# A change to a kernel

A Trainium2 kernel in raw Bass for eight cores. Each change is traced through the code before it is run; then its result is given, and at the end why.

## The inputs

From the reference program:

~~~python
D_MODEL = 1024
BATCH = 8
SEQ = 2048
DEPTH = 1
DEC_BATCH = 128
DEC_SEQ = 8
S5_WIDTH = D_MODEL // 2
S5_GROUP = 16
S5_GROUPS = S5_WIDTH // S5_GROUP
S5_STATE = 64
GM_WIDTH = D_MODEL // 2
GM_HEADS = 8
GM_HEAD_DIM = GM_WIDTH // GM_HEADS
CHUNK = 128
D_FF = ((8 * D_MODEL // 3 + 127) // 128) * 128
CONV_W = 3
IN_COLS = S5_WIDTH + 2 * GM_WIDTH + 2 * D_MODEL
EPS = 1e-6
def setup_inputs(seed: int = 0) -> dict:
    key = jax.random.key(seed)
    ks = jax.random.split(key, 40)
    f32 = jnp.float32
    def nrm(k, shape, scale):
        return jax.random.normal(k, shape, f32) * scale
    n_idx = jnp.arange(S5_STATE, dtype=f32)
    return {
        'x_prompt': nrm(ks[0], (BATCH, SEQ, D_MODEL), 1.0),
        'x_sample': nrm(ks[1], (DEC_BATCH, DEC_SEQ, D_MODEL), 1.0),
        'c_prompt': nrm(ks[2], (BATCH, D_MODEL), 1.0),
        'c_sample': nrm(ks[3], (DEC_BATCH, D_MODEL), 1.0),
        'state_ssm_re': nrm(ks[4], (DEPTH, DEC_BATCH, S5_GROUPS, S5_STATE), 0.5),
        'state_ssm_im': nrm(ks[5], (DEPTH, DEC_BATCH, S5_GROUPS, S5_STATE), 0.5),
        'state_ffn_conv': nrm(ks[6], (DEPTH, DEC_BATCH, CONV_W - 1, 2 * D_FF), 1.0),
        'norm1_g': 1.0 + nrm(ks[7], (DEPTH, D_MODEL), 0.02),
        'norm2_g': 1.0 + nrm(ks[8], (DEPTH, D_MODEL), 0.02),
        'w_ada': nrm(ks[9], (DEPTH, D_MODEL, 6 * D_MODEL), 0.3 * D_MODEL ** -0.5),
        'b_ada': nrm(ks[10], (DEPTH, 6 * D_MODEL), 0.02),
        'w_in': nrm(ks[11], (DEPTH, D_MODEL, IN_COLS), D_MODEL ** -0.5),
        's5_a_re': -0.5 + nrm(ks[12], (DEPTH, S5_GROUPS, S5_STATE), 0.01),
        's5_a_im': jnp.pi * n_idx + nrm(ks[13], (DEPTH, S5_GROUPS, S5_STATE), 0.01),
        's5_log_dt': jax.random.uniform(ks[14], (DEPTH, S5_GROUPS), f32, math.log(1e-3), math.log(1e-1)),
        's5_b_re': nrm(ks[15], (DEPTH, S5_GROUPS, S5_STATE, S5_GROUP), (2.0 * S5_GROUP) ** -0.5),
        's5_b_im': nrm(ks[16], (DEPTH, S5_GROUPS, S5_STATE, S5_GROUP), (2.0 * S5_GROUP) ** -0.5),
        's5_c_re': nrm(ks[17], (DEPTH, S5_GROUPS, S5_GROUP, S5_STATE), (2.0 * S5_STATE) ** -0.5),
        's5_c_im': nrm(ks[18], (DEPTH, S5_GROUPS, S5_GROUP, S5_STATE), (2.0 * S5_STATE) ** -0.5),
        's5_d': nrm(ks[19], (DEPTH, S5_GROUPS, S5_GROUP), 0.5),
        'w_s5_glu': nrm(ks[20], (DEPTH, S5_WIDTH, 2 * D_MODEL), S5_WIDTH ** -0.5),
        'b_s5_glu': nrm(ks[21], (DEPTH, 2 * D_MODEL), 0.02),
        'gm_ln_g': 1.0 + nrm(ks[22], (DEPTH, GM_WIDTH), 0.02),
        'gm_ln_b': nrm(ks[23], (DEPTH, GM_WIDTH), 0.02),
        'gm_w_sp': nrm(ks[24], (DEPTH, GM_HEADS, CHUNK, CHUNK), CHUNK ** -0.5),
        'gm_b_sp': 1.0 + nrm(ks[25], (DEPTH, GM_HEADS, CHUNK), 0.02),
        'w_gm_out': nrm(ks[26], (DEPTH, GM_WIDTH, D_MODEL), GM_WIDTH ** -0.5),
        'w_out': nrm(ks[27], (DEPTH, D_MODEL, D_MODEL), D_MODEL ** -0.5),
        'w_up': nrm(ks[28], (DEPTH, D_MODEL, 2 * D_FF), D_MODEL ** -0.5),
        'w_conv': nrm(ks[29], (DEPTH, CONV_W, 2 * D_FF), CONV_W ** -0.5),
        'b_conv': nrm(ks[30], (DEPTH, 2 * D_FF), 0.02),
        'w_down': nrm(ks[31], (DEPTH, D_FF, D_MODEL), D_FF ** -0.5),
        'final_g': 1.0 + nrm(ks[32], (D_MODEL,), 0.02),
    }
~~~

## The kernel

This version passes the check below. Parts that the changes do not touch are left out, as marked.

~~~python
import contextlib
import math
import numpy as np
import concourse.bass as bass
import concourse.mybir as mybir
from concourse.bass_utils import run_bass_kernel_spmd
F32 = mybir.dt.float32
BF16 = mybir.dt.bfloat16
I32 = mybir.dt.int32
AF = mybir.ActivationFunctionType
ALU = mybir.AluOpType
NCORES = 8
D = 1024
T = 2176
NT = 17
# ... lines 16 to 39 left out
def stage_front(nc, K):
    pb, pp, ident, hT, uT = K.pb, K.pp, K.ident, K.hT, K.uT
    with contextlib.ExitStack() as ph:
# ... lines 43 to 56 left out
        NX = 8
        xt = [mk("xt%d" % i, [128, D]) for i in range(NX)]
        dg = [mk("dg%d" % i, [128, 128]) for i in range(NX)]
# ... lines 60 to 108 left out
        s_x = [K.sem("a_x_slot%d" % i) for i in range(NX)]
        s_sq, s_sd, s_rc, s_dg = K.sem("a_sumsq"), K.sem("a_std"), K.sem("a_rstd"), K.sem("a_diag")
        s_tr, s_eva, s_evd, s_smp = K.sem("a_turned"), K.sem("a_hT_act"), K.sem("a_hT_dve"), K.sem("a_sample_gained")
        s_ups, s_ua = K.sem("u_psum"), K.sem("u_evict")
        def ss(t):
            return K.rs_all[:, t:t + 1]
# ... lines 115 to 118 left out
        with nc.Block() as block:
            @block.sync
            def _(e):
# ... lines 122 to 126 left out
                for ri, src in enumerate((K.cre, K.cim)):
                    for v in range(2):
                        e.dma_start(out=Cn[ri][:, :, v, :], in_=src.rearrange("(b g) h p -> (g h) b p", b=4)).then_inc(s_C, 16)
                for ri, src in enumerate((K.bre, K.bim)):
# ... lines 131 to 137 left out
                for t in range(NX):
                    e.dma_start(out=xt[t][:], in_=K.x[t * 128:(t + 1) * 128, :]).then_inc(s_x[t], 16)
# ... lines 140 to 143 left out
                for t in range(NX, NT):
                    e.wait_ge(s_tr, 8 * ((t - NX) // 4 + 1))
                    e.dma_start(out=xt[t % NX][:], in_=K.x[t * 128:(t + 1) * 128, :]).then_inc(s_x[t % NX], 16)
# ... lines 147 to 171 left out
            def _(e):
# ... lines 173 to 230 left out
                def turn(b):
                    for k in range(8):
# ... lines 233 to 237 left out
                        for tt in range(4):
# ... lines 239 to 241 left out
                            ins = e.matmul(pb[g % 3][:, tt * 128:(tt + 1) * 128], xt[t % NX][:, k * 128:(k + 1) * 128], dg[t % NX][:], start=True, stop=True)
                        ins.then_inc(s_tr, 1)
                def turn_sample():
# ... lines 245 to 247 left out
                    for k in range(8):
                        ins = e.matmul(pb[k // 4][:, (k % 4) * 128:(k % 4 + 1) * 128], xt[0][:, k * 128:(k + 1) * 128], dg[0][:], start=True, stop=True)
                        if k % 4 == 3:
                            ins.then_inc(s_tr, 1)
# ... lines 252 to 283 left out
            def _(e):
# ... lines 285 to 311 left out
                def square(t):
                    e.wait_ge(s_x[t % NX], 16 * (t // NX + 1))
                    if t:
                        e.wait_ge(s_sq, t)
                    e.activation(K.junk[:], xt[t % NX][:], AF.Square, accum_out=ss(t)).then_inc(s_sq, 1)
                def root(t):
                    e.wait_ge(s_sq, t + 1)
                    e.activation(ss(t), ss(t), AF.Sqrt, scale=1.0 / D, bias=eps[:, 0:1]).then_inc(s_sd, 1)
# ... lines 320 to 326 left out
                def evict(b):
                    for k in range(0, 8, 2):
                        g = 8 * b + k
                        e.wait_ge(s_tr, g + 1)
# ... lines 331 to 378 left out
            def _(e):
# ... lines 380 to 502 left out
                def diag(t):
                    e.wait_ge(s_sd, t + 1)
                    e.reciprocal(ss(t), ss(t)).then_inc(s_rc, 1)
                    if t >= NX:
                        e.wait_ge(s_tr, 8 * ((t - NX) // 4 + 1))
                    e.wait_ge(s_rc, t + 1)
                    e.tensor_scalar(dg[t % NX][:], ident[:], ss(t), None, ALU.mult).then_inc(s_dg, 1)
                def evict(b, k):
                    g = 8 * b + k
                    e.wait_ge(s_tr, g + 1)
# ... lines 513 to 638 left out
                for h in range(2):
                    e.wait_ge(s_tr, 33 + h)
# ... lines 641 to 651 left out
def mod_rows(nc, K, mk, tag, bada, row, wad=None):
# ... lines 653 to 679 left out
def stage_s5(nc, K):
    pb, pp, ident, uT, gy5T, fin_p = K.pb, K.pp, K.ident, K.uT, K.gy5T, K.fin_p
    K.s_wgm = K.sem("g_w_in")
    K.s_out5 = K.sem("s_states_out")
    with contextlib.ExitStack() as ph:
# ... lines 685 to 709 left out
        at = {it: n for n, it in enumerate(ring)}
        upto = [sum(kind != "mod" for kind, _ in ring[:n + 1]) for n in range(len(ring))]
        with nc.Block() as block:
            @block.sync
            def _(e):
# ... lines 715 to 728 left out
                for ri, (dst_s, dst_p) in enumerate(((K.sreo, K.pre), (K.simo, K.pim))):
# ... lines 730 to 732 left out
                for ri, dst_p in enumerate((K.pre, K.pim)):
# ... lines 734 to 960 left out
    K.mw = [[mk("%s%d" % (nm, i), [128, kc, 128], BF16) for i in range(2)] for nm, kc in (("wga", 8), ("wgb", 8), ("wz1", 4), ("wz2", 4), ("wyb", 4))]
    K.s_mw = [K.sem("m_w_slot%d" % i) for i in range(2)]
# ... lines 963 to 971 left out
    K.load_mw = load_mw
def up_weights(nc, K):
    K.NW = 4
    K.wu = [K.gyR[:, i * 2048:(i + 1) * 2048].rearrange("p (k g c) -> p k g c", k=8, g=2) for i in range(K.NW)]
    K.s_wu = [K.sem("f_wup_slot%d" % i) for i in range(K.NW)]
    def load_wu(e, n):
        i = n % 22
        e.dma_start(out=K.wu[n % K.NW][:, :, 0, :], in_=cw(K.wup[:, i * 128:(i + 1) * 128])).then_inc(K.s_wu[n % K.NW], 16)
        e.dma_start(out=K.wu[n % K.NW][:, :, 1, :], in_=cw(K.wup[:, DFF + i * 128:DFF + (i + 1) * 128])).then_inc(K.s_wu[n % K.NW], 16)
    K.load_wu = load_wu
def stage_gm_merge(nc, K):
    pb, ident, hT, ygT, wGM = K.pb, K.ident, K.hT, K.ygT, K.wGM
    gy5Tf, mergedT, bgl, regA, regB = K.gy5Tf, K.mergedT, K.bgl, K.regA, K.regB
    with contextlib.ExitStack() as ph:
        def mk(name, shape, dt=F32):
            return ph.enter_context(nc.sbuf_tensor(name, list(shape), dt))
        gu = [regA[:, o:o + 2048].rearrange("p (a c) -> p a c", a=4) for o in (5632, 7680, 0, 5632)] + [regA[:, 7680:8192].rearrange("p (a c) -> p a c", a=4)]
        vg = [regB[:, 9472:9984]] + [regA[:, 2048 + i * 512:2560 + i * 512] for i in range(7)]
        lng_bc, lnb_bc, stmp_, svt = [regB[:, 4096 + i * 512:4608 + i * 512] for i in range(4)]
        stmp = stmp_.rearrange("p (a c) -> p a c", a=4)
        WmT, WmS = [regB[:, 6144 + i * 512:6656 + i * 512].bitcast(BF16).rearrange("p (h t) -> p h t", h=8) for i in range(2)]
        bm = [regB[:, 7168 + i * 512:7680 + i * 512].rearrange("p (a t) -> p a t", a=4) for i in range(2)]
        vb = [regB[:, 8192 + i * 256:8448 + i * 256].bitcast(BF16) for i in range(4)]
        lnb_b = regB[:, 9216:9472].bitcast(BF16)
        wst = [regB[:, 4096 + i * 1024:5120 + i * 1024].rearrange("p (k c) -> p k c", k=8) for i in range(2)]
        gm_p = regB[:, 8192:9216]
        tA = [mk("tA0", [128, 512]), K.junk[:].bitcast(F32)]
        tB = [regA[:, 8704 + i * 512:9216 + i * 512] for i in range(2)]
# ... lines 1000 to 1011 left out
        wad = [regB[:, i * 2048:(i + 1) * 2048].bitcast(BF16).rearrange("p (k c) -> p k c", k=8) for i in range(2)]
# ... lines 1013 to 1034 left out
        first = {c: min(n for n, it in enumerate(items) if it[0] == c) for c in range(8)}
        last = {c: max(n for n, it in enumerate(items) if it[0] == c) for c in range(8)}
        wout_at = {8 + 4 * c: c for c in range(8)}
        mbank = [4 + t % 4 for t in range(12)] + [5, 6, 7, 5, 6]
        tiles = [list(range(4 * b, min(4 * b + 4, NT))) for b in range(5)]
        with nc.Block() as block:
# ... lines 1041 to 1100 left out
            def _(e):
# ... lines 1102 to 1133 left out
                def merge(n):
# ... lines 1135 to 1165 left out
                    e.wait_ge(s_yg, min(4 * b + 4, NT))
# ... lines 1167 to 1334 left out
                    e.wait_ge(s_zb, 2 * n + 1)
                    e.tensor_tensor(ta[:, 0:tn], ta[:, 0:tn], tb[:, 0:tn], ALU.mult).then_inc(s_zb, 1)
                    e.wait_ge(s_yb, n + 1)
                    e.wait_ge(s_sb, n + 1)
                    e.tensor_tensor(tc[:, 0:tn], pb[4][:, 0:tn], tc[:, 0:tn], ALU.mult).then_inc(s_yc, 1)
                    e.wait_ge(s_zb, 2 * n + 2)
                    e.wait_ge(s_yc, n + 1)
                    if n == 0:
                        e.wait_ge(s_yg, 12)
                        e.wait_ge(s_vb, 12)
                    elif n == first[2]:
                        e.wait_ge(s_yg, 17)
                    e.tensor_tensor(mergedT[:, c, t0:t0 + tn], ta[:, 0:tn], tc[:, 0:tn], ALU.add).then_inc(s_mg, 1)
                    if n in wout_at:
                        c = wout_at[n]
                        ms = slice(c * 128, (c + 1) * 128)
                        e.wait_ge(s_gm, 32)
                        e.wait_ge(s_wst[c % 2], 16 * (c // 2 + 1))
                        e.tensor_tensor(K.wos[:, :, ms], wst[c % 2], gm_p[:, ms].unsqueeze(1).to_broadcast([128, 8, 128]), ALU.mult).then_inc(s_wos, 1)
                e.wait_ge(s_io, 4)
                e.tensor_single_scalar(cau, ti4, 0, ALU.is_ge).then_inc(s_b, 1)
                e.tensor_single_scalar(ti2, ti2, 3, ALU.arith_shift_right).then_inc(s_b, 1)
                e.tensor_single_scalar(E8, ti3, 0, ALU.is_equal).then_inc(s_b, 1)
                e.wait_ge(s_b, 2)
                e.tensor_tensor(bm8, ti1, ti2, ALU.is_equal).then_inc(s_b, 1)
                stats(0, (0, 1))
                e.wait_ge(s_b, 4)
                for g in range(2):
                    w = pb[6 + g].rearrange("p (h t) -> p h t", t=128)
                    e.wait_ge(s_wps, g + 1)
                    e.tensor_tensor(WmT[:, 4 * g:4 * g + 4, :], w, cau.unsqueeze(1).to_broadcast([128, 4, 128]), ALU.mult).then_inc(s_wm, 1)
                    e.tensor_tensor(W8[:, 4 * g:4 * g + 4, :], w[0:8, :, 0:8], cau[0:8, 0:8].unsqueeze(1).to_broadcast([8, 4, 8]), ALU.mult).then_inc(s_wm, 1)
                for g in range(2):
                    e.wait_ge(s_wm, 2 * g + 2)
                    for j in range(4):
                        h = 4 * g + j
                        ins = e.tensor_copy(A1[:, h, :].rearrange("p (n j) -> p n j", j=8), W8[:, h, :].unsqueeze(1).to_broadcast([8, 16, 8]))
                    ins.then_inc(s_a1, 1)
                stats(0, (2, 3))
                for g in range(2):
                    e.wait_ge(s_sps, g + 1)
                    e.tensor_tensor(WmS[:, 4 * g:4 * g + 4, :], pb[6 + g].rearrange("p (h t) -> p h t", t=128), bm8.unsqueeze(1).to_broadcast([128, 4, 128]), ALU.mult).then_inc(s_WS, 1)
                e.wait_ge(s_cb, 16)
                e.tensor_copy(lnb_b, lnb_bc).then_inc(s_lb, 1)
                stats(1, (0, 1))
                e.wait_ge(s_cs, 128)
                e.wait_ge(s_bps, 1)
                e.tensor_tensor(bm[0], pb[6].rearrange("p (a t) -> p a t", t=128), bsp[:], ALU.add).then_inc(s_bm, 1)
                e.wait_ge(s_bps, 2)
                e.tensor_tensor(bm[1].rearrange("p a (n j) -> p a n j", j=8), pb[7].rearrange("p (a n j) -> p a n j", n=16, j=8),
                                bsp[:, :, 0:8].unsqueeze(2).to_broadcast([128, 4, 16, 8]), ALU.add).then_inc(s_bm, 1)
                stats(1, (2, 3))
                e.wait_ge(s_bm, 2)
                for b in range(3):
                    scalars(b)
                    gain(b)
                    stats(b + 2, (0, 1))
                    out(tiles[b])
                    stats(b + 2, (2, 3))
                scalars(3)
                scalars(4)
                gain(3)
                gain(4)
                merge(0)
                out([12, 13])
                merge(1)
                out([14, 15])
                merge(2)
                out([16])
                e.tensor_tensor(svt, vg[0], lng_bc, ALU.mult).then_inc(s_sv, 1)
                e.wait_ge(s_sv, 1)
                e.tensor_tensor(svt, svt, lnb_bc, ALU.add).then_inc(s_sv, 1)
                for n in range(3, 40):
                    merge(n)
def stage_out(nc, K):
    pb, pp, mergedT, hT = K.pb, K.pp, K.mergedT, K.hT
    with contextlib.ExitStack() as ph:
        def mk(name, shape, dt=F32):
            return ph.enter_context(nc.sbuf_tensor(name, list(shape), dt))
        NX = 4
# ... lines 1415 to 1422 stand in the diff
        s_x = K.s_xB
        s_st = [K.sem("o_store_slot%d" % i) for i in range(NX)]
        s_v = K.sem("o_dve_step")
        s_ps, s_gx, s_x1 = K.sem("o_psum"), K.sem("o_gated"), K.sem("o_x1")
        s_sq, s_sd, s_rc = K.sem("b_sumsq"), K.sem("b_std"), K.sem("b_rstd")
        s_gn, s_h, s_tr, s_ev = K.sem("b_gained"), K.sem("b_rows"), K.sem("b_turned"), K.sem("b_hT")
        def ss(t):
            return K.rs_all[:, NT + t:NT + t + 1]
        with nc.Block() as block:
            @block.sync
            def _(e):
                for t in range(3, NX):
                    e.dma_start(out=xt[t], in_=K.x[t * 128:(t + 1) * 128, :]).then_inc(s_x[t], 16)
                for k, dst in ((2, gs), (1, sh)):
                    c0 = 2048 + k * D
                    e.dma_start(out=dst[1], in_=K.modrow[1:17, c0:c0 + D].unsqueeze(1).to_broadcast([16, 8, D])).then_inc(s_bc[1], 16)
                for t in range(NT):
                    e.wait_ge(s_x1, 2 * t + 2)
                    e.dma_start(out=K.x1d[t * 128:(t + 1) * 128, :], in_=xt[t % NX]).then_inc(s_st[t % NX], 16)
                    u = t + NX - 1
                    if t and u < NT:
                        e.wait_ge(s_st[u % NX], 16 * (u // NX))
                        e.wait_ge(s_gn, u - NX + 1)
                        e.dma_start(out=xt[u % NX], in_=K.x[u * 128:(u + 1) * 128, :]).then_inc(s_x[u % NX], 16)
                for i in range(NX):
# ... lines 1448 to 1456 stand in the diff
                    t = step
                    if t < NT:
                        w = K.wos if t < 16 else K.wo
                        for h in range(2):
                            if t >= 2:
                                e.wait_ge(s_x1 if t < 18 else s_gx, 2 * (t - 2) + h + 1)
                            for k in range(8):
                                ins = e.matmul(pb[2 * (t % 2) + h], mergedT[:, k, t * 128:(t + 1) * 128], w[:, k, h * 512:(h + 1) * 512],
                                               start=(k == 0), stop=(k == 7))
                            ins.then_inc(s_ps, 1)
                    t = step - 2
                    if t >= 0:
                        e.wait_ge(s_h, t + 1)
                        if t >= 2:
                            e.wait_ge(s_ev, t - 1)
                        for k in range(8):
                            ins = e.transpose(pb[4 + t % 2].bitcast(BF16)[:, k * 128:(k + 1) * 128], hr[t % 2][:, k * 128:(k + 1) * 128], K.identb[:])
                        ins.then_inc(s_tr, 1)
            @block.scalar
            def _(e):
                e.wait_ge(s_v, 1)
                for step in range(NT + 2):
                    t = step
                    if t < NT:
                        e.wait_ge(s_x1, 2 * t + 2)
                        if t:
                            e.wait_ge(s_sq, t)
                        e.activation(K.junk[:], xt[t % NX], AF.Square, accum_out=ss(t)).then_inc(s_sq, 1)
                        e.wait_ge(s_sq, t + 1)
                        e.activation(ss(t), ss(t), AF.Sqrt, scale=1.0 / D, bias=eps[:, 0:1]).then_inc(s_sd, 1)
                    t = step - 2
                    if t >= 0:
                        e.wait_ge(s_tr, t + 1)
                        e.copy(hT[:, :, t * 128:(t + 1) * 128], pb[4 + t % 2].bitcast(BF16).rearrange("p (k c) -> p k c", c=128)).then_inc(s_ev, 1)
            @block.vector
            def _(e):
                e.memset(eps[:], EPS).then_inc(s_v, 1)
                for step in range(NT + 1):
                    t = step
                    if t < NT:
                        x1 = xt[t % NX]
                        e.wait_ge(s_x[t % NX], 16 * (t // NX + 1))
                        for h in range(2):
                            sl = slice(h * 512, (h + 1) * 512)
                            e.wait_ge(s_ps, 2 * t + h + 1)
# ... lines 1502 to 1507 stand in the diff
                    t = step - 1
                    if t >= 0:
                        sm = int(t == 16)
                        x1 = xt[t % NX]
                        if t == 0 or t == 16:
                            e.wait_ge(s_bc[sm], 32)
# ... lines 1514 to 1528 stand in the diff
    with contextlib.ExitStack() as ph:
        def mk(name, shape, dt=F32):
            return ph.enter_context(nc.sbuf_tensor(name, list(shape), dt))
        NW, wu, s_wu = K.NW, K.wu, K.s_wu
        wdn = mk("wdn", [128, 22, D], BF16)
        aT = mk("aT", [128, 22, 1152], BF16)
        Cg = [mk("Cg%d" % i, [128, 1024]) for i in range(2)]
        Cv = [mk("Cv%d" % i, [128, 1024]) for i in range(2)]
        Sg = [mk("Sg%d" % i, [128, 17, 8]) for i in range(2)]
        Sv = [mk("Sv%d" % i, [128, 17, 8]) for i in range(2)]
        tail = mk("tail", [128, 44, 34])
        x1t = [mk("x1t%d" % i, [128, D]) for i in range(2)]
        yt = mk("yt", [128, D])
        so = [yt[0:34, 0:512], yt[0:34, 512:1024]]
        eps = mk("eps", [128, 1])
        gf = [mk("gf_bc%d" % i, [128, D]) for i in range(2)]
        fg = mk("fg_bc", [128, D])
        s_bc = K.sem("f_gates_in")
        s_wd = K.sem("f_wdn_in")
        s_past = K.sem("f_past_taps")
        s_ps = K.sem("f_up_psum")
        s_dn = K.sem("f_down_psum")
        s_tp = K.sem("f_tail_psum")
        s_tap = K.sem("f_tap2")
        s_t1 = K.sem("f_dve_inner")
        s_free = K.sem("f_unit_done")
        s_scv = K.sem("f_sample_conv")
        s_ge, s_sge = K.sem("f_gelu"), K.sem("f_sample_gelu")
        s_at = K.sem("f_aT")
        s_x1 = [K.sem("f_x1_slot%d" % i) for i in range(2)]
        s_yg = K.sem("f_y_gated")
        s_yr = K.sem("f_y_residual")
        s_sq, s_sd, s_rc, s_y = K.sem("f_sumsq"), K.sem("f_std"), K.sem("f_rstd"), K.sem("f_y")
        s_yo = [K.sem("f_y_out_slot%d" % i) for i in range(2)]
        s_co = K.sem("f_tail_rows")
        s_cout = [K.sem("f_tail_out_slot%d" % i) for i in range(2)]
        UP_A = [("up", 0, i, w) for i in range(22) for w in "gv"]
        UP_B0 = [("up", 1, 0, w) for w in "gvs"]
        UP_B = [("up", 1, i, w) for i in range(1, 22) for w in "gvs"]
        units = (UP_A + UP_B0 + [("down", t) for t in range(8)] + UP_B + [("tail", b) for b in range(6)] +
                 [("down", t) for t in range(8, 17)])
        at = {un: u for u, un in enumerate(units)}
        order = [un for un in units if un[0] == "up"]
        n_up = {un: k + 1 for k, un in enumerate(order)}
        def chunk(c, w):
            return c if w == "g" else 22 + c
        with nc.Block() as block:
            @block.gpsimd
            def _(e):
                def load_up(n):
                    part, i = divmod(n - NW, 22)
                    e.wait_ge(s_ps, n_up[("up", part, i, "v" if part == 0 else "s")])
                    K.load_wu(e, n)
                def load_wdn(piece):
                    h, kk = divmod(piece, 2)
                    e.dma_start(out=wdn[:, kk * 11:(kk + 1) * 11, h * 256:(h + 1) * 256],
                                in_=cw(K.wdn[kk * 1408:(kk + 1) * 1408, h * 256:(h + 1) * 256])).then_inc(s_wd, 16)
                def mult(part, i):
                    n = 22 * part + i
                    e.wait_ge(s_ge, n + 1)
                    e.wait_ge(s_free, at[("up", part, i, "v")] + 1)
                    if n == 22:
                        e.wait_ge(s_dn, 16)
                    m = NA if part == 0 else NB - 2
                    e.tensor_tensor(aT[:, i, 0:m], Cg[n % 2][:, 0:m], Cv[n % 2][:, 0:m], ALU.mult).then_inc(s_at, 1)
                def mult_s(i):
                    e.wait_ge(s_sge, i + 1)
                    e.tensor_tensor(aT[:, i, NB - 2:1152], Sg[i % 2][:].rearrange("p n j -> p (n j)")[:, 2:NS],
                                    Sv[i % 2][:].rearrange("p n j -> p (n j)")[:, 2:NS], ALU.mult).then_inc(s_at, 1)
                def residual(m):
                    e.wait_ge(s_x1[m % 2], 16 * (m // 2 + 1))
                    for h in range(2):
                        e.wait_ge(s_yg, 2 * m + h + 1)
                        sl = slice(h * 512, (h + 1) * 512)
                        e.tensor_tensor(x1t[m % 2][:, sl], x1t[m % 2][:, sl], yt[:, sl], ALU.add).then_inc(s_yr, 1)
                wdn_at = (2, 5, 8, 11, 13, 15, 17, 19)
                tmp = Cg[0][:, 0:704].rearrange("p (c n) -> p c n", n=16)
                p0, p1 = past[:, :, 1:17, 0], past[:, :, 1:17, 1]
                w0 = wc[:, :, 0:1].to_broadcast([128, 44, 16])
                w1 = wc[:, :, 1:2].to_broadcast([128, 44, 16])
# ... lines 1609 to 1615 left out
                for i in range(22):
                    load_up(i + NW)
                    if i in wdn_at:
                        load_wdn(wdn_at.index(i))
# ... lines 1620 to 1632 left out
            def _(e):
# ... lines 1634 to 1640 left out
                e.dma_start(out=gf[0][:], in_=K.modrow[0:1, 5120:6144].to_broadcast([128, D])).then_inc(s_bc, 16)
                e.dma_start(out=gf[1][:], in_=K.modrow[1:17, 5120:6144].unsqueeze(1).to_broadcast([16, 8, D])).then_inc(s_bc, 16)
                e.dma_start(out=fg[:], in_=K.fg.rearrange("(o n) -> o n", o=1).to_broadcast([128, D])).then_inc(s_bc, 16)
# ... lines 1644 to 1661 left out
            def _(e):
                for u, un in enumerate(units):
# ... lines 1664 to 1705 left out
            def _(e):
# ... lines 1707 to 1718 left out
                def tap_s(i):
# ... lines 1720 to 1723 left out
                    for half, S in enumerate((Sg[i % 2], Sv[i % 2])):
# ... lines 1725 to 1735 left out
                def final(m):
                    ss = K.rs_all[:, 2 * NT + m:2 * NT + m + 1]
# ... lines 1738 to 1740 left out
                    e.activation(K.junk[:], x1t[m % 2][:], AF.Square, accum_out=ss).then_inc(s_sq, 1)
                    e.wait_ge(s_sq, m + 1)
                    e.activation(ss, ss, AF.Sqrt, scale=1.0 / D, bias=eps[:, 0:1]).then_inc(s_sd, 1)
# ... lines 1744 to 1763 left out
            def _(e):
# ... lines 1765 to 1788 left out
                def conv_s(i):
# ... lines 1790 to 1798 left out
                    for half, (c, S, U) in enumerate(halves):
# ... lines 1800 to 1808 left out
                def down(m):
                    ps = pp[at[("down", m)] % 4]
                    g = gf[int(m == 16)]
                    ss = K.rs_all[:, 2 * NT + m:2 * NT + m + 1]
                    if m:
                        e.wait_ge(s_yr, 2 * m)
                    else:
                        e.wait_ge(s_bc, 48)
# ... lines 1817 to 1827 left out
                    e.reciprocal(ss, ss).then_inc(s_rc, 1)
                    e.wait_ge(s_rc, m + 1)
                    e.scalar_tensor_tensor(x1t[m % 2][:], x1t[m % 2][:], ss, fg[:], ALU.mult, ALU.mult).then_inc(s_y, 1)
# ... lines 1831 to 1857 left out
def build_program():
# ... lines 1859 to 1865 left out
    with contextlib.ExitStack() as st:
        K = Kern(nc, st)
        K.x = din("x", [T, D])
        K.c = din("c", [17, D])
        K.sre = din("sre", [16, 2048])
        K.sim = din("sim", [16, 2048])
        K.scv = din("scv", [32, 2 * DFF])
        K.g1 = din("norm1_g", [D])
        K.g2 = din("norm2_g", [D])
        K.wada = din("w_ada", [D, 6 * D])
        K.bada = din("b_ada", [6 * D])
        K.win = din("w_in", [D, 3584])
        K.are = din("s5_a_re", [32, 64])
        K.aim = din("s5_a_im", [32, 64])
        K.ldt = din("s5_log_dt", [32])
        K.bre = din("s5_b_re", [32, 64, 16])
        K.bim = din("s5_b_im", [32, 64, 16])
        K.cre = din("s5_c_re", [32, 16, 64])
        K.cim = din("s5_c_im", [32, 16, 64])
        K.sd = din("s5_d", [32, 16])
        K.wglu = din("w_s5_glu", [512, 2048])
        K.bglu = din("b_s5_glu", [2048])
        K.lng = din("gm_ln_g", [512])
        K.lnb = din("gm_ln_b", [512])
        K.wsp = din("gm_w_sp", [8, 128, 128])
        K.bsp = din("gm_b_sp", [8, 128])
        K.wgo = din("w_gm_out", [512, D])
        K.wout = din("w_out", [D, D])
        K.wup = din("w_up", [D, 2 * DFF])
        K.wcv = din("w_conv", [3, 2 * DFF])
        K.bcvd = din("b_conv", [2 * DFF])
        K.wdn = din("w_down", [DFF, D])
        K.fg = din("final_g", [D])
        K.y = dout("y", [T, D])
        K.pre = dout("p_re", [32, 64])
        K.pim = dout("p_im", [32, 64])
        K.pcv = dout("p_conv", [2, 2 * DFF])
        K.sreo = dout("s_re", [16, 2048])
        K.simo = dout("s_im", [16, 2048])
        K.scvo = dout("s_conv", [32, 2 * DFF])
        K.sv = dout("s_v", [128, 512])
        K.x1d = scratch("x1_scratch", [T, D])
        K.scr_tab = scratch("scr_tab", [128, 2, 16, 256])
        K.modrow = scratch("mod_rows", [17, 6 * D])
        K.pp = [st.enter_context(nc.psum_tensor("pp%d" % i, [128, 1024], F32)) for i in range(4)]
        K.pb = [K.pp[i // 2][:, (i % 2) * 512:(i % 2 + 1) * 512] for i in range(8)]
        K.ident = K.sb("ident", [128, 128])
        K.identb = K.sb("identb", [128, 128], BF16)
        K.pastT = K.sb("pastT", [128, 44, 17, 2])
        K.wc = K.sb("wc", [128, 44, 3])
        K.bcv = K.sb("bcv", [128, 44])
        K.bgl = K.sb("bgl", [128, 16])
        K.rs_all = K.sb("rs_all", [128, 4 * NT])
        K.junk = K.sb("junk", [128, D], BF16)
        K.hT = K.sb("hT", [128, 8, T], BF16)
        K.gyR = K.sb("gy_region", [128, 4 * NCH * 8], BF16)
        K.gy5T = K.gyR[:].rearrange("p (q c s) -> p q c s", q=4, s=8)
        K.gy5Tf = K.gyR[:].rearrange("p (q t) -> p q t", q=4)
        with contextlib.ExitStack() as mix:
# ... lines 1925 to 1950 left out
            K.regA = mk("regA", [128, 9728])
            K.regB = mk("regB", [128, 9984])
            K.mergedT = K.regA[:].bitcast(BF16)[:, 0:8 * T].rearrange("p (k t) -> p k t", k=8)
            K.xtB = [K.regB[:, i * D:(i + 1) * D] for i in range(3)]
            K.gm_s = K.regB[:, 3072:4096]
            K.sh2, K.gs2 = K.regB[:, 6144:7168], K.regB[:, 7168:8192]
# ... lines 1957 to 2007 left out
~~~

## The check

Each version is built for the chip and then run in the instruction-level simulator with its race detector on. The run must end, and the outputs must be finite and agree with the reference within bounds. A version can fail by a data race, a semaphore race, a deadlock, NaN or inf, wrong values, a read of memory that it has not written, or a refusal by the build. The simulator fills memory that was never written with NaN and refuses most reads of bytes that still belong to an earlier tile.

## Change 1, to the kernel above

~~~diff
--- before.py
+++ after.py
@@ -1415,8 +1415,8 @@
         sh = [K.sh2, K.regB[:, 4096:5120]]
         gs = [K.gs2, K.regB[:, 5120:6144]]
         xt = K.xtB + [mk("xtB3", [128, D])[:]]
-        xg = K.regA[:, 8704:9728]
-        yg = K.regB[:, 8192:9216]
+        xg = [K.regA[:, 8704:9728], K.regB[:, 8192:9216]]
+        yg = xg[0]
         hr = [mk("hrB0", [128, D], BF16)[:], K.regB[:, 9216:9728].bitcast(BF16)]
         eps = mk("eps_b", [128, 1])
         s_bc = [K.s_bc2, K.sem("o_mod_bc_in1")]
@@ -1448,9 +1448,16 @@
                     e.wait_ge(s_st[i], 16 * ((NT - 1 - i) // NX + 1))
             @block.gpsimd
             def _(e):
-                for n, t in enumerate((3, 5, 8, 11)):
-                    e.wait_ge(s_x[t % NX], 16 * (t // NX + 1))
-                    K.load_wu(e, n)
+                for t in range(NT):
+                    sm = int(t == 16)
+                    if t == 0 or t == 16:
+                        e.wait_ge(s_bc[sm], 32)
+                    e.wait_ge(s_gn, t + 1)
+                    if t >= 2:
+                        e.wait_ge(s_tr, t - 1)
+                    e.tensor_tensor(hr[t % 2], xg[t % 2], sh[sm], ALU.add).then_inc(s_h, 1)
+                    if t in (0, 2, 5, 8):
+                        K.load_wu(e, (0, 2, 5, 8).index(t))
             @block.tensor
             def _(e):
                 for step in range(NT + 2):
@@ -1502,6 +1509,8 @@
                             if t < 16:
                                 e.tensor_tensor(x1[:, sl], pb[2 * (t % 2) + h], x1[:, sl], ALU.add).then_inc(s_x1, 1)
                             else:
+                                if h == 0:
+                                    e.wait_ge(s_h, 15)
                                 e.tensor_tensor(yg[:, sl], pb[2 * (t % 2) + h], K.gm_s[:, sl], ALU.mult).then_inc(s_gx, 1)
                                 e.wait_ge(s_gx, h + 1)
                                 e.tensor_tensor(x1[:, sl], yg[:, sl], x1[:, sl], ALU.add).then_inc(s_x1, 1)
@@ -1514,15 +1523,11 @@
                         e.wait_ge(s_sd, t + 1)
                         e.reciprocal(ss(t), ss(t)).then_inc(s_rc, 1)
                         e.wait_ge(s_rc, t + 1)
-                        if t:
-                            e.wait_ge(s_h, t)
+                        if t >= 2:
+                            e.wait_ge(s_h, t - 1)
                         if t == 16:
                             e.wait_ge(s_x1, 34)
-                        e.scalar_tensor_tensor(xg, x1[:], ss(t), gs[sm], ALU.mult, ALU.mult).then_inc(s_gn, 1)
-                        e.wait_ge(s_gn, t + 1)
-                        if t >= 2:
-                            e.wait_ge(s_tr, t - 1)
-                        e.tensor_tensor(hr[t % 2], xg, sh[sm], ALU.add).then_inc(s_h, 1)
+                        e.scalar_tensor_tensor(xg[t % 2], x1[:], ss(t), gs[sm], ALU.mult, ALU.mult).then_inc(s_gn, 1)
 NA, NB, NS = 1024, 1020, 136
 def stage_ffn(nc, K):
     pp, ident, h2T, wc, bcv, past = K.pp, K.ident, K.hT, K.wc, K.bcv, K.pastT
~~~

### Trace

1. The hunks in diff order.
 - Names: `xg` becomes a pair, `regA[8704:9728]` and `regB[8192:9216]`, and `yg` moves to `xg[0]`.
 - GpSimd: the four `s_x` waits go. A 17-trip loop adds `sh` to `xg` into `hr`, increments `s_h`, and calls `K.load_wu` at t = 0, 2, 5, 8.
 - Vector, residual part at t=16: a new `e.wait_ge(s_h, 15)` before the first write of `yg`.
 - Vector, norm part: the add into `hr`, its `s_gn` wait and its `s_tr` wait leave. The wait before writing `xg` becomes `s_h >= t - 1` from t=2 on.

2. Placement. `mergedT` takes `8 * T` = 17408 bf16 of regA, which is 8704 fp32 columns, so `xg[0]` starts exactly after it. regB in this stage holds xtB 0–3072, gm_s 3072–4096, sh[1] 4096–5120, gs[1] 5120–6144, sh2 6144–7168, gs2 7168–8192, then xg[1] 8192–9216 and hr[1] 9216–9728. Nothing overlaps. Could `K.wo` or `K.wos`, whose declarations are left out, lie under xg[1]? Each is [128, 8, 1024], and `mergedT[:, k, ...]` is bf16 beside them; even at 2 bytes an element such a tensor takes 4096 fp32 columns, and regB has only 256 unassigned. It closes. No allocation grows.

3. Earlier contents of regB[8192:9216]. That range is `gm_p` in the merge stage, with `vb` in the same bytes before it. xg[1] used to be written only at t=16 (as `yg`) and is now written from t=1. Could a load of `gm_p` still be in flight? The vector queue waits `e.wait_ge(s_gm, 32)` before reading `gm_p` there, and those reads belong to the earlier `nc.Block()`. The last user of the bytes is thus in a finished block. It closes for the printed accesses.

4. GpSimd operands. `e.tensor_tensor(hr[t % 2], xg[t % 2], sh[sm], ALU.add)` has two fp32 SBUF inputs and a bf16 SBUF output, all [128, 1024]. The Trainium skill's PSUM page bars GpSimd from PSUM; none of these is PSUM. Each lane reads its own partition, so the skill's GPSIMD warning about consecutive Pool instructions crossing cores does not arise. The operands are legal.

5. Inputs of the add. `xg[t % 2]` is written by the `scalar_tensor_tensor` that increments `s_gn`, and GpSimd waits `s_gn >= t + 1`: 1 at t=0, 9 at t=8, 17 at t=16. `sh[0]` is covered by `e.wait_ge(s_bc[0], 32)` at t=0, the same count the vector queue uses for its pair. `sh[1]`: the sync queue sends two DMAs of 16 to `s_bc[1]`, one for `gs[1]` and one for `sh[1]`, so 32 requires both in full. At t=16 GpSimd makes this wait itself. All inputs are written and ordered.

6. Reuse of `hr`. Does add t overwrite rows that TensorE still transposes? At t=2 GpSimd waits `s_tr >= 1`, so transpose 0, the last reader of hr[0], is complete; at t=8 it waits 7, covering transposes 0–6; at t=16 it waits 15, covering 0–14. `ins.then_inc(s_tr, 1)` sits on the last of the eight transposes, and the skill's TensorE page states that matmuls complete in program order. TensorE waits `s_h >= t + 1` before reading. Both directions are ordered.

7. Reuse of `xg`. At t=2 the vector queue waits `s_h >= 1`, so add 0, the only earlier reader of xg[0], is complete. At t=3 it waits 2 before xg[1]; at t=9 it waits 8, covering add 7. At t=16 it waits 15, covering add 14. Trips 0 and 1 have no earlier reader in this block. Is `s_h` met by a wrong increment? Every increment now comes from the single GpSimd loop, and add t is itself gated by `s_gn >= t + 1`. Value 15 therefore names adds 0–14. Closed.

8. `yg` in xg[0]. In vector step 16 the residual part of t=16 comes before the norm part of t=15. Before the first `yg` write, `s_h >= 15` has retired add 14, which was the last reader of xg[0], and add 14 itself followed the write counted by `s_gn` 15. Add 15 may still be pending, but it uses xg[1], which the norm of t=15 writes next in that step. For h=1 the h=0 wait still covers the other half. Then `e.wait_ge(s_gx, h + 1)` orders each read of `yg` after its write. In step 17 the write of xg[0] for t=16 waits `s_x1 >= 34`, so both residual adds that read `yg` are complete. GpSimd add 16 waits `s_gn` 17, so it cannot consume gated data by mistake.

9. The removed `s_gn` and `s_h` self-waits on the vector queue. The next vector operations work on `x1` of another tile, on `ss`, or on PSUM, or reuse `xg` (as `yg` too) behind the `s_h` waits of steps 7 and 8. Did the removed `s_gn` wait protect a reload of xt? The sync queue keeps its own `e.wait_ge(s_gn, u - NX + 1)` and `s_st` wait before each reload. For u=4 that is `s_gn >= 1`, the read of tile 0. The vector queue then waits `s_x[0] >= 32` before rewriting slot 0. The reciprocal still has its `s_rc` wait. Nothing is left uncovered.

10. Cycles at the start. Vector step 0 adds tile 0 and ScalarE produces `s_sd` 1. Vector step 1 adds tile 1 (TensorE step 1 needs no `s_h`) and issues the norm of 0, giving `s_gn` 1. GpSimd add 0 follows, giving `s_h` 1, which TensorE step 2 waits for. At t=8 the norm waits `s_h` 7; add 6 needs `s_gn` 7 and `s_tr` 5, meaning transpose 4, issued in TensorE step 6. Its matmul needed only `s_x1` of tile 4. No loop forms.

11. Cycles at the end. Vector step 16 waits `s_h` 15. Add 14 needs `s_gn` 15, issued in vector step 15, and `s_tr` 13, from TensorE step 14. That step's transpose 12 needs `s_h` 13 and `s_ev` 11, and ScalarE gives the latter in its step 12. Matmul 16 needs `s_x1` only up to tile 14, so `s_ps` 33 and 34 arrive. Add 16 waits `s_tr` 15, from TensorE step 16, whose transpose 14 needs `s_h` 15. Transpose 16 waits `s_h` 17 and `s_ev` 15; ScalarE supplies 15 in step 16 after `s_x1` 34. All queues drain.

12. Weight loads. `(0, 2, 5, 8).index(t)` yields n = 0, 1, 2, 3, each a distinct slot of `K.wu` in gyR. The printed lines of this stage never touch gyR, so the old `s_x` waits only paced the DMAs. Each slot still gets two increments of 16 on its own semaphore. The loads remain on GpSimd, and the loads from n=4 remain in the next stage.

13. Forecast. No fault was found. The riskiest access is the `yg` write into xg[0] at t=16, while GpSimd still lags behind; `e.wait_ge(s_h, 15)` closes it, with `s_x1 >= 34` guarding the way back. The arithmetic and the rounding point into `hr` are the same as before. What remains is the left-out allocations and helpers. The version is expected to pass.

Verdict before the run: it passes the check (chance of passing: 94 in 100).

### Result

The version passed the check.

## Why change 1 passed

A near version deadlocked:

~~~text
DeadlockException: Deadlock detected!
simulate(): machine quiescent with 5 timeline(s) still parked — deadlock:
  Core 0: DVE waits for PL, PL waits for DVE.
  Core 0: DVE is stuck at I-7106 (EventSemaphore, just before kernel.py:1514): b_rows (Sem214) is 15 and must be >= 16. PL I-6349 (TensorTensor, kernel.py:1458) would add 1, but comes 2 instructions after I-6347, where PL is stuck; 1 more instruction would add to it.
[cut]
~~~

From that version to this one:

~~~diff
--- before.py
+++ after.py
@@ -1417,5 +1417,5 @@
         xt = K.xtB + [mk("xtB3", [128, D])[:]]
         xg = [K.regA[:, 8704:9728], K.regB[:, 8192:9216]]
-        yg = K.regB[:, 8192:9216]
+        yg = xg[0]
         hr = [mk("hrB0", [128, D], BF16)[:], K.regB[:, 9216:9728].bitcast(BF16)]
         eps = mk("eps_b", [128, 1])
@@ -1511,5 +1511,5 @@
                             else:
                                 if h == 0:
-                                    e.wait_ge(s_h, 16)
+                                    e.wait_ge(s_h, 15)
                                 e.tensor_tensor(yg[:, sl], pb[2 * (t % 2) + h], K.gm_s[:, sl], ALU.mult).then_inc(s_gx, 1)
                                 e.wait_ge(s_gx, h + 1)
~~~

The easiest place to break is tile 16 on the vector queue. In that step the residual part of tile 16 writes `yg` before the norm part of tile 15 issues, and `yg` now shares memory with one of the two `xg` buffers that GpSimd reads late.

With `yg = xg[0]`, the last earlier reader of those bytes is add 14, so `e.wait_ge(s_h, 15)` suffices. Add 14 needs `s_gn` 15, which the vector queue gave one step earlier, so the wait can always be met. The way back is held by `e.wait_ge(s_x1, 34)`: tile 16's norm writes `xg[0]` only after both residual adds have read `yg`.

The near version put `yg` in `regB[:, 8192:9216]`, the bytes of `xg[1]`. Their last reader in the stage is add 15, and `e.wait_ge(s_h, 16)` waits for it, although in the vector queue's order tile 15's norm comes after this `yg` write and the last earlier reader is add 13. Add 15 waits `s_gn` 16, and that increment sits on tile 15's `scalar_tensor_tensor`, later in the same vector step, behind the wait. The message shows this: `b_rows` "is 15 and must be >= 16", DVE waits for PL and PL for DVE. The printed part of the message does not name the count PL lacks, but it puts PL two instructions before the add. There the code has `e.wait_ge(s_gn, t + 1)`, with only the `s_tr` wait between, so at t=15 the missing count is `s_gn` 16. The rule comes from the code: a queue cannot wait for a count that depends on its own later instruction.

On a chip. No chip run of this version is shown, and a pass in the simulator leaves that open.

The trace in hindsight. The forecast was right. Step 8 decided it: it placed tile 16's `yg` write before tile 15's norm, named add 14 as the last reader of `xg[0]`, and closed the return with `s_x1 >= 34`. Step 11 then showed that `s_h` 15 is reachable, since add 14 needs only `s_gn` 15 and `s_tr` 13. 

Step 2 inferred from size, not from a printed declaration, that `K.wo` and `K.wos` stay clear of `xg[1]`. Step 3 rested on printed accesses to `gm_p`. The pass settles both doubts for the simulated run, along with the cycles examined in steps 10 and 11.

To carry over. When an add moves to another engine and a scratch buffer shares one of its double buffers, find the last reader of that buffer and check that the count waited for needs no instruction issued later on the waiting queue.
